# Filler matmuls on the tensor engine during the context back phase (attention jobs and expert selection)

A Trainium2 kernel in raw Bass, reviewed for correctness before it was run.

## The reference

~~~python
import jax, jax.numpy as jnp
from jax import lax
import numpy as np
D_MODEL = 1024
BATCH = 1
SEQ = 256
DEPTH = 2
GRID_W = 64
CTX_LEN = 256
CONV_CH = 256
CONV_WIDTH = 31
NAT_HEADS = 4
NAT_HEAD_DIM = 64
NAT_W = NAT_HEADS * NAT_HEAD_DIM
NAT_KH = 8
NAT_KW = 16
FNET_GROUPS = 4
FNET_GROUP_DIM = 64
FNET_W = FNET_GROUPS * FNET_GROUP_DIM
GQA_Q_HEADS = 8
GQA_KV_HEADS = 2
GQA_HEAD_DIM = 64
GQA_Q_W = GQA_Q_HEADS * GQA_HEAD_DIM
GQA_KV_W = GQA_KV_HEADS * GQA_HEAD_DIM
GQA_WINDOW = 128
GQA_BLOCK = 128
ROPE_BASE = 10000.0
PEER_HEADS = 8
PEER_N_KEYS = 128
PEER_N_EXPERTS = PEER_N_KEYS * PEER_N_KEYS
PEER_TOPK = 16
PEER_D_KEY = 256
PEER_CHUNK = 128
N_BRANCH = 4
LN_EPS = 1e-5
NEG_INF = -1e30
DEEPNORM_ALPHA = (2 * DEPTH) ** 0.25
DEEPNORM_BETA = (8 * DEPTH) ** -0.25
IN_SIZES = (2 * CONV_CH, NAT_W, NAT_W, NAT_W, FNET_W, GQA_Q_W, GQA_KV_W, GQA_KV_W, N_BRANCH * D_MODEL)
IN_TOTAL = sum(IN_SIZES)
kernel_name = "hybrid_parallel_branch_peer_diffusion_block"
def layer_norm(x, g=None, b=None):
    xf = x.astype(jnp.float32)
    mu = jnp.mean(xf, -1, keepdims=True)
    var = jnp.mean(jnp.square(xf - mu), -1, keepdims=True)
    y = (xf - mu) * lax.rsqrt(var + LN_EPS)
    if g is not None:
        y = y * g.astype(jnp.float32) + b.astype(jnp.float32)
    return y.astype(x.dtype)
def modulate(x, shift, scale):
    return layer_norm(x) * (1.0 + scale) + shift
def split_in(p):
    offs = np.cumsum(IN_SIZES)[:-1].tolist()
    return jnp.split(p, offs, axis=-1)
def to_heads(t, h):
    return t.reshape(*t.shape[:-1], h, t.shape[-1] // h)
def conformer_conv(p_conv, conv_w, conv_b, ln_g, ln_b):
    a, g = jnp.split(p_conv, 2, axis=-1)
    h = a * jax.nn.sigmoid(g)
    h = lax.conv_general_dilated(h, conv_w[:, None, :], window_strides=(1,),
                                 padding=[(CONV_WIDTH // 2, CONV_WIDTH // 2)],
                                 dimension_numbers=('NWC', 'WIO', 'NWC'),
                                 feature_group_count=CONV_CH) + conv_b
    return jax.nn.silu(layer_norm(h, ln_g, ln_b))
def fourier_mix(p_f):
    B, T, _ = p_f.shape
    h = p_f.astype(jnp.float32).reshape(B, T, FNET_GROUPS, FNET_GROUP_DIM)
    h = jnp.fft.fftn(h, axes=(1, 3), norm='ortho').real
    return h.reshape(B, T, FNET_W).astype(p_f.dtype)
def axial_rope(x, rows, cols):
    half = x.shape[-1] // 2
    quarter = half // 2
    freqs = ROPE_BASE ** (-jnp.arange(quarter, dtype=jnp.float32) / quarter)
    def rot(xa, pos):
        ang = pos.astype(jnp.float32)[:, None] * freqs
        cos = jnp.cos(ang)[None, :, None, :]
        sin = jnp.sin(ang)[None, :, None, :]
        x1, x2 = xa[..., :quarter], xa[..., quarter:]
        return jnp.concatenate([x1 * cos - x2 * sin, x1 * sin + x2 * cos], -1)
    xf = x.astype(jnp.float32)
    out = jnp.concatenate([rot(xf[..., :half], rows), rot(xf[..., half:], cols)], -1)
    return out.astype(x.dtype)
def context_attention(q, k, v):
    B, L, H, dh = q.shape
    s = jnp.einsum('blhd,bmhd->bhlm', q, k).astype(jnp.float32) * dh ** -0.5
    p = jax.nn.softmax(s, -1).astype(q.dtype)
    return jnp.einsum('bhlm,bmhd->blhd', p, v).reshape(B, L, H * dh)
def neighbourhood_attention(q, k, v, kc, vc, rpb):
    B, S, H, dh = q.shape
    rows = S // GRID_W
    kh = min(NAT_KH, rows)
    scale = dh ** -0.5
    qg = q.reshape(B, rows, GRID_W, H, dh)
    kg = k.reshape(B, rows, GRID_W, H, dh)
    vg = v.reshape(B, rows, GRID_W, H, dh)
    col = jnp.arange(GRID_W)
    cstart = jnp.clip(col - NAT_KW // 2, 0, GRID_W - NAT_KW)
    cidx = cstart[:, None] + jnp.arange(NAT_KW)[None, :]
    dc = cidx - col[:, None] + (NAT_KW - 1)
    def one_row(r):
        rstart = jnp.clip(r - kh // 2, 0, rows - kh)
        q_r = lax.dynamic_index_in_dim(qg, r, axis=1, keepdims=False)
        k_band = lax.dynamic_slice_in_dim(kg, rstart, kh, axis=1)
        v_band = lax.dynamic_slice_in_dim(vg, rstart, kh, axis=1)
        k_nb = k_band[:, :, cidx]
        v_nb = v_band[:, :, cidx]
        dr = rstart + jnp.arange(kh) - r + (NAT_KH - 1)
        bias = rpb[:, dr][:, :, dc].transpose(0, 2, 1, 3)
        s_nb = jnp.einsum('bchd,bwckhd->bhcwk', q_r, k_nb).astype(jnp.float32) * scale
        s_nb = (s_nb + bias[None].astype(jnp.float32)).reshape(B, H, GRID_W, kh * NAT_KW)
        s_ctx = jnp.einsum('bchd,blhd->bhcl', q_r, kc).astype(jnp.float32) * scale
        probs = jax.nn.softmax(jnp.concatenate([s_nb, s_ctx], -1), -1).astype(q.dtype)
        p_nb = probs[..., :kh * NAT_KW].reshape(B, H, GRID_W, kh, NAT_KW)
        p_ctx = probs[..., kh * NAT_KW:]
        return (jnp.einsum('bhcwk,bwckhd->bchd', p_nb, v_nb)
                + jnp.einsum('bhcl,blhd->bchd', p_ctx, vc))
    out = lax.map(one_row, jnp.arange(rows))
    return out.transpose(1, 0, 2, 3, 4).reshape(B, S, H * dh)
def window_gqa_latent(q, k, v, kc, vc, sink):
    B, S, _, dh = q.shape
    G = GQA_KV_HEADS
    R = GQA_Q_HEADS // G
    L = kc.shape[1]
    nb = S // GQA_BLOCK
    scale = dh ** -0.5
    qb = q.reshape(B, nb, GQA_BLOCK, G, R, dh)
    pad = ((0, 0), (GQA_BLOCK, GQA_BLOCK), (0, 0), (0, 0))
    kp = jnp.pad(k, pad).reshape(B, nb + 2, GQA_BLOCK, G, dh)
    vp = jnp.pad(v, pad).reshape(B, nb + 2, GQA_BLOCK, G, dh)
    kband = jnp.concatenate([kp[:, :-2], kp[:, 1:-1], kp[:, 2:]], axis=2)
    vband = jnp.concatenate([vp[:, :-2], vp[:, 1:-1], vp[:, 2:]], axis=2)
    qpos = jnp.arange(S).reshape(nb, GQA_BLOCK)
    kpos = jnp.arange(nb)[:, None] * GQA_BLOCK - GQA_BLOCK + jnp.arange(3 * GQA_BLOCK)[None, :]
    kp3 = kpos[:, None, :]
    valid = (jnp.abs(kp3 - qpos[:, :, None]) <= GQA_WINDOW) & (kp3 >= 0) & (kp3 < S)
    s_band = jnp.einsum('bnqgrd,bnkgd->bgrnqk', qb, kband).astype(jnp.float32) * scale
    s_band = jnp.where(valid, s_band, NEG_INF)
    s_ctx = jnp.einsum('bnqgrd,blgd->bgrnql', qb, kc).astype(jnp.float32) * scale
    s_sink = jnp.broadcast_to(sink.astype(jnp.float32).reshape(1, G, R, 1, 1, 1),
                              (B, G, R, nb, GQA_BLOCK, 1))
    probs = jax.nn.softmax(jnp.concatenate([s_band, s_ctx, s_sink], -1), -1).astype(q.dtype)
    nk = 3 * GQA_BLOCK
    out = (jnp.einsum('bgrnqk,bnkgd->bnqgrd', probs[..., :nk], vband)
           + jnp.einsum('bgrnql,blgd->bnqgrd', probs[..., nk:nk + L], vc))
    return out.reshape(B, S, GQA_Q_HEADS * dh)
def gqa_context(q, k, v, sink):
    B, L, _, dh = q.shape
    G = GQA_KV_HEADS
    R = GQA_Q_HEADS // G
    qg = q.reshape(B, L, G, R, dh)
    s = jnp.einsum('blgrd,bmgd->bgrlm', qg, k).astype(jnp.float32) * dh ** -0.5
    s_sink = jnp.broadcast_to(sink.astype(jnp.float32).reshape(1, G, R, 1, 1), (B, G, R, L, 1))
    probs = jax.nn.softmax(jnp.concatenate([s, s_sink], -1), -1)[..., :L].astype(q.dtype)
    return jnp.einsum('bgrlm,bmgd->blgrd', probs, v).reshape(B, L, GQA_Q_HEADS * dh)
def merge_branches(y_a, y_b, y_c, y_d, gate_logits, w_a, w_b, w_c, w_d, w_o):
    g = jax.nn.sigmoid(gate_logits).reshape(*gate_logits.shape[:-1], N_BRANCH, D_MODEL)
    m = (g[..., 0, :] * (y_a @ w_a) + g[..., 1, :] * (y_b @ w_b)
         + g[..., 2, :] * (y_c @ w_c) + g[..., 3, :] * (y_d @ w_d))
    return m @ w_o
def peer_ffn(u, wq, k1, k2, eu, ev):
    B, T, D = u.shape
    xs = u.reshape(-1, PEER_CHUNK, D)
    half = PEER_D_KEY // 2
    def chunk(xc):
        q = (xc @ wq).reshape(PEER_CHUNK, PEER_HEADS, 2, half)
        s1 = jnp.einsum('thd,hnd->thn', q[:, :, 0], k1).astype(jnp.float32)
        s2 = jnp.einsum('thd,hnd->thn', q[:, :, 1], k2).astype(jnp.float32)
        v1, i1 = lax.top_k(s1, PEER_TOPK)
        v2, i2 = lax.top_k(s2, PEER_TOPK)
        cand = (v1[..., :, None] + v2[..., None, :]).reshape(PEER_CHUNK, PEER_HEADS, -1)
        cidx = (i1[..., :, None] * PEER_N_KEYS + i2[..., None, :]).reshape(PEER_CHUNK, PEER_HEADS, -1)
        top_s, pos = lax.top_k(cand, PEER_TOPK)
        eidx = jnp.take_along_axis(cidx, pos, -1)
        g = jax.nn.softmax(top_s, -1).astype(xc.dtype)
        h = jax.nn.gelu(jnp.einsum('thkd,td->thk', eu[eidx], xc), approximate=False)
        return jnp.einsum('thk,thkd->td', g * h, ev[eidx])
    return lax.map(chunk, xs).reshape(B, T, D)
def setup_inputs(seed: int = 0) -> dict:
    key = jax.random.key(seed)
    ks = jax.random.split(key, 28)
    f32 = jnp.float32
    D = D_MODEL
    L = DEPTH
    def nrm(k, shape, s):
        return jax.random.normal(k, shape, f32) * s
    return {
        "x": nrm(ks[0], (BATCH, SEQ, D), 1.0),
        "c": nrm(ks[1], (BATCH, D), 1.0),
        "ctx": nrm(ks[2], (BATCH, CTX_LEN, D), 1.0),
        "c_ctx": nrm(ks[3], (D,), 1.0),
        "w_ada": nrm(ks[4], (L, D, 6 * D), D ** -0.5),
        "b_ada": nrm(ks[5], (L, 6 * D), 0.01),
        "w_in": nrm(ks[6], (L, D, IN_TOTAL), D ** -0.5),
        "b_in": nrm(ks[7], (L, IN_TOTAL), 0.01),
        "conv_w": nrm(ks[8], (L, CONV_WIDTH, CONV_CH), CONV_WIDTH ** -0.5),
        "conv_b": nrm(ks[9], (L, CONV_CH), 0.01),
        "conv_ln_g": 1.0 + nrm(ks[10], (L, CONV_CH), 0.1),
        "conv_ln_b": nrm(ks[11], (L, CONV_CH), 0.01),
        "nat_rpb": nrm(ks[12], (L, NAT_HEADS, 2 * NAT_KH - 1, 2 * NAT_KW - 1), 0.1),
        "gqa_sink": nrm(ks[13], (L, GQA_Q_HEADS), 1.0),
        "w_branch_a": nrm(ks[14], (L, CONV_CH, D), CONV_CH ** -0.5),
        "w_branch_b": nrm(ks[15], (L, NAT_W, D), NAT_W ** -0.5),
        "w_branch_c": nrm(ks[16], (L, FNET_W, D), FNET_W ** -0.5),
        "w_branch_d": nrm(ks[17], (L, GQA_Q_W, D), GQA_Q_W ** -0.5),
        "w_out": nrm(ks[18], (L, D, D), D ** -0.5 * DEEPNORM_BETA),
        "ln1_g": 1.0 + nrm(ks[19], (L, D), 0.1),
        "ln1_b": nrm(ks[20], (L, D), 0.01),
        "peer_wq": nrm(ks[21], (L, D, PEER_HEADS * PEER_D_KEY), D ** -0.5),
        "peer_k1": nrm(ks[22], (L, PEER_HEADS, PEER_N_KEYS, PEER_D_KEY // 2), (PEER_D_KEY // 2) ** -0.5),
        "peer_k2": nrm(ks[23], (L, PEER_HEADS, PEER_N_KEYS, PEER_D_KEY // 2), (PEER_D_KEY // 2) ** -0.5),
        "peer_u": nrm(ks[24], (L, PEER_N_EXPERTS, D), D ** -0.5),
        "peer_v": nrm(ks[25], (L, PEER_N_EXPERTS, D), DEEPNORM_BETA),
        "ln2_g": 1.0 + nrm(ks[26], (L, D), 0.1),
        "ln2_b": nrm(ks[27], (L, D), 0.01),
    }
def reference(x, c, ctx, c_ctx, w_ada, b_ada, w_in, b_in, conv_w, conv_b, conv_ln_g, conv_ln_b,
              nat_rpb, gqa_sink, w_branch_a, w_branch_b, w_branch_c, w_branch_d, w_out,
              ln1_g, ln1_b, peer_wq, peer_k1, peer_k2, peer_u, peer_v, ln2_g, ln2_b):
    S = x.shape[1]
    t = jnp.arange(S)
    pos_row = t // GRID_W
    pos_col = t % GRID_W
    xc = ctx
    for i in range(DEPTH):
        mod_l = (jax.nn.silu(c) @ w_ada[i] + b_ada[i])[:, None, :]
        mod_c = jax.nn.silu(c_ctx) @ w_ada[i] + b_ada[i]
        sh1_l, sc1_l, g1_l, sh2_l, sc2_l, g2_l = jnp.split(mod_l, 6, axis=-1)
        sh1_c, sc1_c, g1_c, sh2_c, sc2_c, g2_c = jnp.split(mod_c, 6, axis=-1)
        pc = modulate(xc, sh1_c, sc1_c) @ w_in[i] + b_in[i]
        c_conv, c_nq, c_nk, c_nv, c_f, c_gq, c_gk, c_gv, c_gate = split_in(pc)
        nk_c = to_heads(c_nk, NAT_HEADS)
        nv_c = to_heads(c_nv, NAT_HEADS)
        gk_c = to_heads(c_gk, GQA_KV_HEADS)
        gv_c = to_heads(c_gv, GQA_KV_HEADS)
        pl = modulate(x, sh1_l, sc1_l) @ w_in[i] + b_in[i]
        l_conv, l_nq, l_nk, l_nv, l_f, l_gq, l_gk, l_gv, l_gate = split_in(pl)
        y_a = conformer_conv(l_conv, conv_w[i], conv_b[i], conv_ln_g[i], conv_ln_b[i])
        y_b = neighbourhood_attention(to_heads(l_nq, NAT_HEADS), to_heads(l_nk, NAT_HEADS),
                                      to_heads(l_nv, NAT_HEADS), nk_c, nv_c, nat_rpb[i])
        y_c = fourier_mix(l_f)
        y_d = window_gqa_latent(axial_rope(to_heads(l_gq, GQA_Q_HEADS), pos_row, pos_col),
                                axial_rope(to_heads(l_gk, GQA_KV_HEADS), pos_row, pos_col),
                                to_heads(l_gv, GQA_KV_HEADS), gk_c, gv_c, gqa_sink[i])
        mix = merge_branches(y_a, y_b, y_c, y_d, l_gate, w_branch_a[i], w_branch_b[i],
                             w_branch_c[i], w_branch_d[i], w_out[i])
        x = layer_norm(DEEPNORM_ALPHA * x + g1_l * mix, ln1_g[i], ln1_b[i])
        ffn = peer_ffn(modulate(x, sh2_l, sc2_l), peer_wq[i], peer_k1[i], peer_k2[i], peer_u[i], peer_v[i])
        x = layer_norm(DEEPNORM_ALPHA * x + g2_l * ffn, ln2_g[i], ln2_b[i])
        if i < DEPTH - 1:
            yc_a = conformer_conv(c_conv, conv_w[i], conv_b[i], conv_ln_g[i], conv_ln_b[i])
            yc_b = context_attention(to_heads(c_nq, NAT_HEADS), nk_c, nv_c)
            yc_c = fourier_mix(c_f)
            yc_d = gqa_context(to_heads(c_gq, GQA_Q_HEADS), gk_c, gv_c, gqa_sink[i])
            mix_c = merge_branches(yc_a, yc_b, yc_c, yc_d, c_gate, w_branch_a[i], w_branch_b[i],
                                   w_branch_c[i], w_branch_d[i], w_out[i])
            xc = layer_norm(DEEPNORM_ALPHA * xc + g1_c * mix_c, ln1_g[i], ln1_b[i])
            ffn_c = peer_ffn(modulate(xc, sh2_c, sc2_c), peer_wq[i], peer_k1[i], peer_k2[i],
                             peer_u[i], peer_v[i])
            xc = layer_norm(DEEPNORM_ALPHA * xc + g2_c * ffn_c, ln2_g[i], ln2_b[i])
    return x
_drawn_inputs = setup_inputs
def setup_inputs(seed=0):
    import zlib
    import numpy as np
    out = dict(_drawn_inputs(seed))
    spreads = {}
    factors = {'b_in': 4.754,
     'conv_b': 16.24,
     'conv_ln_b': 22.208,
     'nat_rpb': 5.342,
     'gqa_sink': 8.0,
     'ln2_b': 2.857}
    for name, (base, spread) in spreads.items():
        noise = np.random.default_rng([zlib.crc32(name.encode()), seed]).standard_normal(out[name].shape)
        drawn = base * np.exp(spread * noise) if base else spread * noise
        out[name] = __import__('jax').numpy.asarray(drawn.astype(out[name].dtype))
    for name, factor in factors.items():
        out[name] = (out[name] * factor).astype(out[name].dtype)
    return out
~~~

## The kernel before

This version passed the check below.

Parts that the change does not touch are left out, as marked.

~~~python
import concourse.bass as bass
from concourse import mybir
from contextlib import ExitStack
F32 = mybir.dt.float32
BF16 = mybir.dt.bfloat16
U32 = mybir.dt.uint32
ALU = mybir.AluOpType
ACT = mybir.ActivationFunctionType
AX = mybir.AxisListType.X
D = 1024
P = 128
TOK = 256
TT = TOK // P
KD = D // P
DEPTH = 2
GRID_W = 64
ROWS = TOK // GRID_W
TAPS = 31
DH = 64
NAT_H, GQA_H = 4, 8
RPB_W = 31
NAT_DR = 15
NB = 4
HEADS, TOPK, NKEY = 8, 16, 128
SEG = 2 * HEADS
PAIR_B, PAIR_C = TOPK, TOPK + 7 * 8
PAIRS = PAIR_C + 8
LN_EPS = 1e-5
ALPHA = (2 * DEPTH) ** 0.25
SCALE = DH ** -0.5
LOWEST = -3.0e38
C_NV, C_GQ, C_GK, C_GV, C_GATE = 8, 12, 16, 17, 18
R_ADA, R_CB, R_CG, R_CLB, R_GQ, R_CW, R_L1, R_L2, R_END = 50, 98, 100, 102, 104, 108, 170, 186, 202
GRP = 4
SLOTS = 8
ZW = 63
NG = TOK // GRP
NR = NG // TT
NW = 3
LEAD = 6
TILE = 2 * D
GATE_A = TILE + 4 * P
GATE_B = TILE + 6 * P
SLOT = GATE_B
WAVE = TT * 2 * TOK + 2 * P + P + 2 * TOK
SM = 3
# ... lines 47 to 57 left out
UNITS_CV = [("T", 0, 0, ("cv", 0)), ("T", 0, 1, ("cv", 1)), ("T", 1, 0, ("cv", 2)), ("T", 1, 1, ("cv", 3))]
UNITS_Q = [("T", 2, 0, ("nq", 0)), ("T", 2, 1, ("nq", 1))]
UNITS_K = [("T", 3, 0, ("nk", 0)), ("T", 3, 1, ("nk", 1))]
UNITS_V = [("N", 4, 0, 0), ("N", 4, 0, 1)]
UNITS_F = [("N", 5, 1, 0), ("N", 5, 1, 1)]
UNITS_GQ = [("Q", 6, 0, ("gq", 0)), ("Q", 6, 1, ("gq", 1)), ("Q", 7, 0, ("gq", 2)), ("Q", 7, 1, ("gq", 3))]
UNITS_GKV = [("T", 8, 0, ("gk", 0)), ("V", 8, 1, 0), ("V", 8, 1, 1)]
ALL_UNITS = UNITS_CV + UNITS_Q + UNITS_K + UNITS_V + UNITS_F + UNITS_GQ + UNITS_GKV
KV_UNITS = UNITS_K + UNITS_V + UNITS_GKV
REST_UNITS = UNITS_CV + UNITS_Q + UNITS_F + UNITS_GQ
KV0 = Front(0, 1, KV_UNITS, False)
FL0 = Front(0, 0, ALL_UNITS, True)
FC0 = Front(0, 1, REST_UNITS, True)
FL1 = Front(1, 0, ALL_UNITS, True)
KV1 = Front(1, 1, KV_UNITS, False)
BL0 = Back(0, 0, LAT0, FL0, (8, 24))
BC0 = Back(0, 1, CTX0, FC0, None)
BL1 = Back(1, 0, LAT1, FL1, None)
OF = {LAT0: BL0, CTX0: BC0, LAT1: BL1}
ORDER = [LAT0, CTX0, LAT1]
SCRIPT = [("ada", 0, 0, 4), ("norm", KV0), ("ada", 0, 4, 8), ("front", KV0), ("norm", FL0), ("front", FL0), ("back", BL0),
# ... lines 79 to 84 left out
SHARE = {"ada": 1.0, "ln": 1.5, "unit": 0.9, "fft": 0.9, "rope": 1.2, "job": 1.2, "conv": 1.3, "gate": 1.1, "out": 0.9,
         "sum": 1.5, "rows": 2.5, "wq": 0.95, "sel": 2.5, "res": 2.0}
TILE_READY = "tile ready"
# ... lines 88 to 129 left out
JOBS = attention_jobs()
NORM_COUNTS = dict(stat=1, std=1, xn=TT)
TURN_COUNTS = dict(xnT=TT, u_ready=TT)
LN_COUNTS = {**NORM_COUNTS, **TURN_COUNTS}
BACK_COUNTS = dict(S=24, sm=24, exp=24, pn=24, ptp=24, pts=24, O=24, y=24, conv_done=1, cmean=1, csq=1, cvar=1,
# ... lines 135 to 137 left out
RES_COUNTS = dict(stat=TT, std=TT, rows2=3 * TT, y_mixed=TT, y_scaled=TT, x_new=TT)
# ... lines 139 to 147 left out
def build(nc, x, ctx, ccols, cols_c, w_ada, w_in, w_gate, w_out, w_q, w_key, b_in, nat_bias, gqa_sink, peer_uv0, peer_uv1,
          ident_c, wave_c, band_c, iota_c, strip_c, out):
    es = ExitStack()
    with es:
        def sb(name, shape, dt=F32):
            return es.enter_context(nc.sbuf_tensor(name, shape, dt))
        def sem(name):
            return es.enter_context(nc.semaphore(name))
# ... lines 156 to 171 left out
        W = sb("W", [P, NW, SLOT])
        X = sb("X", [P, 2, TT, D])
# ... lines 174 to 183 left out
        sink = sb("sink", [P, GQA_H])
        ident = sb("ident", [P, P])
        band = sb("band", [P, TT, TOK])
        iota_b = sb("iota_b", [P, TOPK], BF16)
        iota = sb("iota", [P, TOPK])
# ... lines 189 to 222 left out
        PT = part(scr, SM * 2 * TOK, [2 * TOK])
# ... lines 224 to 247 left out
        PS = es.enter_context(nc.psum_tensor("PS", [P, 8 * 512], F32))
        xrows = nc.dram_tensor("xrows", [3, TOK, 3, D], BF16, kind="Internal").ap()
# ... lines 250 to 318 left out
        def _(sp):
# ... lines 320 to 331 left out
            def ada(l, lo, hi):
                for i in range(lo, hi):
# ... lines 334 to 336 left out
                    if l == 0 and i == 7:
                        layer_rows(0)
                        sp.dma_start(X[:, 0], x[0].rearrange("(t p) d -> p t d", p=P)).then_inc(x_land[0], 16)
                        for dst, src in [(band[:, :, :], band_c), (iota[:, :], iota_c)]:
                            sp.dma_start(dst, src).then_inc(consts, 16)
                        sp.dma_start(bias[:, :, :, :], nat_bias[0]).then_inc(bias_s, 16)
# ... lines 343 to 379 left out
            def residual(f, tt):
                if f == LAT1:
                    a = at_of["residual", f]
                    sp.wait_ge(a["x_new"], a.at("x_new", tt + 1))
                    sp.dma_start(out[0, tt * P:(tt + 1) * P], X[:, 0, tt, :]).then_inc(out_s, 16)
            for dst, src in [(cc[:, :, :], ccols), (ident[:, :], ident_c), (cols[:, :, :], cols_c), (strips[:, :], strip_c)]:
                sp.dma_start(dst, src).then_inc(first, 16)
            parts = dict(ada=ada, norm=norm, front=front, back=back, residual=residual)
# ... lines 388 to 392 left out
        def _(pool):
            G = nc.gpsimd
# ... lines 395 to 484 left out
                whole = q * TOK + n
                if whole >= SLOTS:
                    pool.wait_ge(weighed, (whole - SLOTS) // GRP + 1)
                t = token(n // GRP, n % GRP)
                slot, _ = slot_of(q, n)
                pool.indirect_dma_start(ring[:, slot, :], None, (peer_uv0, peer_uv1)[b.l],
                                        bass.IndirectOffsetOnAxis(eT[:, f % 2, t:t + 1], 0)).then_inc(row_land[slot], 16)
            def ask_ahead():
                while asked[0] < min(weave.done + 1 + LEAD, weave.ready):
                    ask(asked[0])
                    asked[0] += 1
            def experts():
                while True:
                    ask_ahead()
                    yield
            weave.run(dict(ada=ada, norm=norm, front=front, back=back, residual=residual), experts(), ask_ahead)
        @block.tensor
        def _(pe):
            T = nc.tensor
            tiles = [0]
            def arrived():
                n = tiles[0]
                tiles[0] += 1
                pe.wait_ge(w_land[n % NW], 16 * (n // NW + 1))
                return n % NW
            def ada_product(l, i, pb):
                a = 24 * l + i
                s_ = arrived()
                if a >= 24:
                    pe.wait_ge(ada_c, a)
                elif a >= 2:
                    pe.wait_ge(ada_c, a - 1)
                for k in range(KD):
                    last = T.matmul(PS[32 * (k % 4):32 * (k % 4) + 32, pb * 512:pb * 512 + 2 * P], silu_c[:, k, :],
                                    W[:, s_, k * 2 * P:(k + 1) * 2 * P], start=(k < 4), stop=(k >= 4))
                last.then_inc(ada_p, 1)
            def ada_turn(l, i, cb):
                a = 24 * l + i
                pe.wait_ge(ada_c, a + 1)
                for c in range(2):
                    last = T.matmul(bank(cb, 4 * i + 2 * c, 4 * i + 2 * c + 2), stage_c[:, a % 2, c * P:(c + 1) * P],
                                    strips[:, :], start=True, stop=True)
                last.then_inc(ada_t, 1)
            def ada(l, lo, hi):
                for i in range(lo, hi):
                    ada_product(l, i, 2 + i % 2)
                    if i > lo:
                        ada_turn(l, i - 1, 4)
                    if i == hi - 1:
                        ada_turn(l, i, 4)
                    yield "ada"
            def norm(r):
                for tt in range(TT):
                    yield "ln"
            def transposes(a, normed):
                for tt in range(TT):
                    pe.wait_ge(normed["xn"], normed.at("xn", tt + 1))
                    for k in range(KD):
                        last = T.transpose(bank(2 + 2 * tt + k // 4, (k % 4) * P, (k % 4 + 1) * P),
                                           scratch[:, tt, k * P:(k + 1) * P], ident[:, :])
                    last.then_inc(a["xnT"], 1)
                    yield "ln"
            def row(at, col):
                for k in range(KD):
                    last = T.matmul(bank(at + k // 4, (k % 4) * P, (k % 4 + 1) * P),
                                    col[:, k:k + 1].to_broadcast([P, P]), ident[:, :], start=True, stop=True)
                return last
            def front(r):
                a = at_of["front", r]
                u_ = ut_of(r)
                if r is KV0:
                    pe.wait_ge(mod_s, 1)
                yield from transposes(a, at_of["norm", r])
                pe.wait_ge(a["u_ready"], a.at("u_ready", TT))
                kinds = [u[0] in "TQ" for u in r.units]
                slot = None
                def evacuated(m):
                    if kinds[m]:
                        pe.wait_ge(a["unit_act"], a.at("unit_act", sum(kinds[:m + 1])))
                    else:
                        pe.wait_ge(a["unit_dve"], a.at("unit_dve", m + 1 - sum(kinds[:m + 1])))
                for n, (kind, tile, blk, dst) in enumerate(r.units):
                    if not n or r.units[n - 1][1] != tile:
                        slot = arrived()
                    if n >= 4:
                        evacuated(n - 4)
                    for k in range(KD):
                        wk = W[:, slot, k * 2 * P:(k + 1) * 2 * P]
                        go = dict(start=(k == 0), stop=(k == KD - 1))
                        if kind in "TQ":
                            last = T.matmul(bank(2 + n % 4, 0, TOK), wk[:, blk * P:(blk + 1) * P], u_[:, k, :], **go)
                        elif kind == "N":
                            last = T.matmul(bank(2 + n % 4, 0, TOK), u_[:, k, dst * P:(dst + 1) * P], wk, **go)
                        else:
                            last = T.matmul(bank(2 + n % 4, 0, P), u_[:, k, dst * P:(dst + 1) * P], wk[:, P:2 * P], **go)
                        if k == KD // 2 - 1:
                            yield "unit"
                    last.then_inc(a["unit"], 1)
                    yield "unit"
                na, nu = sum(kinds), len(r.units)
                pe.wait_ge(a["unit_dve"], a.at("unit_dve", nu - na))
                pe.wait_ge(a["unit_act"], a.at("unit_act", na))
                if not r.own:
                    return
                assert arrived() == wave_slot[r]
                dft, dftg, rot, _ = waves(r)
                for q in range(4):
                    cs, ct = q // 2, q % 2
                    for tt in range(TT):
                        last = T.matmul(bank(2 + q, 0, TOK), nvf[r.s][:, tt, 2 * P + ct * P:2 * P + (ct + 1) * P],
                                        dft[:, tt, cs, :], start=(tt == 0), stop=(tt == TT - 1))
                    last.then_inc(a["unit"], 1)
                    if q % 2:
                        yield "fft"
                pe.wait_ge(a["unit_act"], a.at("unit_act", na + 4))
                for ct in range(2):
                    for cs in range(2):
                        last = T.matmul(bank(2 + ct, 0, TOK), dftg[:, cs, :], fs[:, cs, ct, :],
                                        start=(cs == 0), stop=(cs == 1))
                    last.then_inc(a["unit"], 1)
                yield "fft"
                pe.wait_ge(a["unit_act"], a.at("unit_act", na + 6))
                if r.s == 0:
                    for q in range(5):
                        last = T.matmul(PS[:, 2 * 512 + q * TOK:2 * 512 + (q + 1) * TOK], rot, gqk[:, q, :],
                                        start=True, stop=True)
                    last.then_inc(a["ropemm"], 1)
                    yield "rope"
                    pe.wait_ge(a["roped"], a.at("roped", 1))
                    yield "rope"
            def back(b):
                a, l, s = at_of["back", b], b.l, b.s
                nk = 4 if s == 0 else 2
                def scores(n):
                    br, h, qt = JOBS[n]
                    if n >= 2:
                        pe.wait_ge(a["sm"], a.at("sm", n - 1))
                    if br == 0:
                        o = (h % 2) * DH
                        q_ = nq[o:o + DH, h // 2, qt * P:(qt + 1) * P]
                        ks = [nkb[st][o:o + DH, h // 2, :] for st in ((0, 1) if s == 0 else (1,))]
                    else:
                        o = (h // 4) * DH
                        q_ = gqk[o:o + DH, h % 4, qt * P:(qt + 1) * P]
                        ks = [gqk[o:o + DH, 4, :], gkc[o:o + DH, :]] if s == 0 else [gkc[o:o + DH, :]]
                    for m, k_ in enumerate(ks):
                        last = T.matmul(bank(2 + n % 2, m * TOK, (m + 1) * TOK), q_, k_, start=True, stop=True)
                    last.then_inc(a["S"], 1)
                def transposed(n):
                    pe.wait_ge(a["pn"], a.at("pn", n + 1))
                    if n >= 1:
                        pe.wait_ge(a["pts"], a.at("pts", n))
                    for q in range(nk):
                        last = T.transpose(bank(4, q * P, (q + 1) * P), Sm[:, n % SM, q * P:(q + 1) * P], ident[:, :])
                    last.then_inc(a["ptp"], 1)
                def values(n):
                    br, h, qt = JOBS[n]
                    pe.wait_ge(a["pts"], a.at("pts", n + 1))
                    if n >= 1:
                        pe.wait_ge(a["y"], a.at("y", n))
                    o = (h % 2) * DH
                    for q in range(nk):
                        st = (0, 0, 1, 1)[q] if s == 0 else 1
                        if br == 0:
                            v_ = nvf[st][:, q % 2, h * DH:(h + 1) * DH]
                        else:
                            v_ = gvb[st][:, q % 2, (h // 4) * DH:(h // 4 + 1) * DH]
                        last = T.matmul(PS[o:o + DH, 5 * 512:5 * 512 + P], v_, PT[:, q * P:(q + 1) * P],
                                        start=(q == 0), stop=(q == nk - 1))
                    last.then_inc(a["O"], 1)
                scores(0)
                for n in range(len(JOBS) + 3):
                    if n + 1 < len(JOBS):
                        scores(n + 1)
                    if 2 <= n < len(JOBS) + 2:
                        transposed(n - 2)
                    if n >= 3:
                        values(n - 3)
                    if b.ada:
                        lo, hi = b.ada
                        if lo + n < hi:
                            ada_product(l, lo + n, 6 + n % 2)
                        if 1 <= n <= hi - lo:
                            ada_turn(l, lo + n - 1, 0)
                    yield "job"
                pe.wait_ge(a["conv_done"], a.at("conv_done", 1))
                for q in range(2):
                    last = T.matmul(bank(2, 0, TOK), ones[:, :], hacc[:, q, :], start=(q == 0), stop=(q == 1))
                last.then_inc(a["cmean"], 1)
                yield "conv"
                pe.wait_ge(a["csq"], a.at("csq", 1))
                for q in range(2):
                    last = T.matmul(bank(2, TOK, 2 * TOK), ones[:, :], hsq[:, q, :], start=(q == 0), stop=(q == 1))
                last.then_inc(a["cvar"], 1)
                yield "conv"
                pe.wait_ge(a["y"], a.at("y", len(JOBS)))
                pe.wait_ge(a["ya"], a.at("ya", 1))
                for j in range(KD):
                    at = 0
                    for g, kt in enumerate((2, 2, 2, 4)):
                        n = 4 * j + g
                        if g % 2 == 0:
                            slot = arrived()
                            first_kt = at
                        if n >= 4:
                            pe.wait_ge(a["merged"], a.at("merged", n - 3))
                        wg = W[:, slot, 0:TILE].rearrange("p (k b n) -> p k b n", k=KD, b=2)
                        for k in range(KD):
                            T.matmul(bank(2 + n % 4, 0, TOK), wg[:, k, g % 2, :], uT[:, k, :],
                                     start=(k == 0), stop=(k == KD - 1))
                            if k == KD // 2 - 1:
                                yield "gate"
                        for k in range(kt):
                            last = T.matmul(bank(2 + n % 4, TOK, 2 * TOK), W[:, slot, TILE + (at - first_kt + k) * P:TILE + (at - first_kt + k + 1) * P],
                                            yb[:, at + k, :], start=(k == 0), stop=(k == kt - 1))
                        at += kt
                        last.then_inc(a["gate"], 1)
                        yield "gate"
                pe.wait_ge(a["macc"], a.at("macc", KD))
                slot = None
                for n in range(KD):
                    if n % 2 == 0:
                        slot = arrived()
                    if n >= 4:
                        pe.wait_ge(a["wo_s"], a.at("wo_s", n - 3))
                    for k in range(KD):
                        last = T.matmul(bank(2 + n % 4, 0, TOK), W[:, slot, k * 2 * P + n % 2 * P:k * 2 * P + (n % 2 + 1) * P],
                                        mT[:, k, :], start=(k == 0), stop=(k == KD - 1))
                        if k == KD // 2 - 1:
                            yield "out"
                    last.then_inc(a["wo"], 1)
                    yield "out"
                pe.wait_ge(a["wo_s"], a.at("wo_s", KD))
                for tt in range(TT):
                    for k in range(KD):
                        last = T.transpose(bank(2 + 2 * tt + k // 4, (k % 4) * P, (k % 4 + 1) * P),
                                           oT[:, k, tt * P:(tt + 1) * P], ident[:, :])
                    last.then_inc(a["resT"], 1)
                    yield "sum"
                for q in range(2):
                    pe.wait_ge(a["rsum"], a.at("rsum", q + 1))
                    row(2 + 2 * q, cols[:, l, R_L1 + q * KD:R_L1 + (q + 1) * KD]).then_inc(a["rowp"], 1)
                yield "sum"
                yield "sum"
                pe.wait_ge(a["x_mid"], a.at("x_mid", TT))
                yield from transposes(a, a)
                for tt in range(TT):
                    pe.wait_ge(a["u_ready"], a.at("u_ready", tt + 1))
                    for k in range(KD):
                        last = T.transpose(bank(2 + 2 * tt + k // 4, (k % 4) * P, (k % 4 + 1) * P),
                                           uT[:, k, tt * P:(tt + 1) * P], ident[:, :])
                    last.then_inc(a["urow"], 1)
                    yield "rows"
                for u in range(21):
                    if u < 16:
                        if u % 2 == 0:
                            slot = arrived()
                        if u == 0:
                            pe.wait_ge(a["xread"], a.at("xread", 1))
                        if u >= 2:
                            pe.wait_ge(a["wo_s"], a.at("wo_s", KD + u - 1))
                        for k in range(KD):
                            last = T.matmul(bank(2 + u % 2, 0, TOK),
                                            W[:, slot, k * 2 * P + u % 2 * P:k * 2 * P + (u % 2 + 1) * P], uT[:, k, :],
                                            start=(k == 0), stop=(k == KD - 1))
                            if k == KD // 2 - 1:
                                yield "wq"
                        last.then_inc(a["wo"], 1)
                    else:
                        yield "wq"
                    if u >= 4 and (u % 4 == 1 and u < 16 or u == 16):
                        c = (u - 1) // 4 - 1 if u < 16 else 3
                        pe.wait_ge(a["wo_s"], a.at("wo_s", KD + 4 * c + 4))
                        if c == 0:
                            pe.wait_ge(a["kT_land"], a.at("kT_land", 16))
                            pe.wait_ge(a["xread"], a.at("xread", TT))
                        for tt in range(TT):
                            if c:
                                pe.wait_ge(a["sc_s"], a.at("sc_s", 2 * c - 1 + tt))
                            for j in range(4):
                                last = T.matmul(bank(4 + tt, j * P, (j + 1) * P), qT[:, c % 2, j, tt * P:(tt + 1) * P],
                                                kT[:, 4 * c + j, :], start=True, stop=True)
                            last.then_inc(a["sc_ps"], 1)
                    yield "wq"
                pe.wait_ge(a["sc_s"], a.at("sc_s", 8))
                for tt in range(TT):
                    for q in range(8):
                        for i in b.next_ada(tt, q):
                            ada_product(1, i, 2)
                            if i:
                                ada_turn(1, i - 1, 3)
                            if i == 23:
                                ada_turn(1, i, 3)
                        if q == 7:
                            pe.wait_ge(a["sel"], a.at("sel", tt + 1))
                            T.transpose(bank(4 + tt, 0, P), isel[:, 0, :], ident[:, :])
                            T.transpose(bank(4 + tt, P, 2 * P), ts[:, :, :].rearrange("p h k -> p (h k)"), ident[:, :])\
                                .then_inc(a["selT"], 1)
                            if tt == TT - 1:
                                pe.wait_ge(a["sel_s"], a.at("sel_s", 2 * TT))
                                if b.ada:
                                    pe.wait_ge(mod_s, DEPTH + 1)
                        yield "sel"
                    yield TILE_READY
            def residual(f, tt):
                a = at_of["residual", f]
                l, s = OF[f].l, OF[f].s
                r0, r1, r2 = row_banks(f, tt)
                row(r0, mod[:, l, s, 40:48]).then_inc(a["rows2"], 1)
                yield "res"
                if r1 == r0:
                    pe.wait_ge(a["y_mixed"], a.at("y_mixed", tt + 1))
                row(r1, cols[:, l, R_L2:R_L2 + KD]).then_inc(a["rows2"], 1)
                yield "res"
                pe.wait_ge(a["y_mixed"], a.at("y_mixed", tt + 1))
                if r2 == r1:
                    pe.wait_ge(a["y_scaled"], a.at("y_scaled", tt + 1))
                row(r2, cols[:, l, R_L2 + KD:R_L2 + 2 * KD]).then_inc(a["rows2"], 1)
                pe.wait_ge(a["x_new"], a.at("x_new", tt + 1))
                yield "res"
            def experts():
                for q, f in enumerate(ORDER):
                    b = OF[f]
                    a = at_of["back", b]
                    def weigh(g):
                        pe.wait_ge(w_s, q * NG + g + 1)
                        at = g % NR
                        if at == 0 and (q or g):
                            pe.wait_ge(y_out, 2 * q + g // NR)
                        for h in range(2):
                            for k in range(GRP):
                                slot, _ = slot_of(q, g * GRP + k)
                                last = T.matmul(PS[k * NR:(k + 1) * NR, (6 + h) * 512:(7 + h) * 512],
                                                zcol[:, g % 2, k, NR - 1 - at:2 * NR - 1 - at],
                                                ring[:, slot, D + h * 512:D + (h + 1) * 512],
                                                start=(at == 0), stop=(at == NR - 1))
                        last.then_inc(weighed, 1)
                    for n in range(TOK):
                        g, k = n // GRP, n % GRP
                        whole = q * TOK + n
                        if n == 0:
                            pe.wait_ge(a["sel_s"], a.at("sel_s", 2))
                        if k == 0:
                            pe.wait_ge(xr_land[g % 2], 16 * (q * NG // 2 + g // 2 + 1) * GRP)
                        if whole:
                            pe.wait_ge(dotted, whole - (1 if n and x_bank(q, n) != x_bank(q, n - 1) else 0))
                        for h in range(2):
                            last = T.matmul(bank(x_bank(q, n) + h), onesb[32 * k:32 * k + 3, :],
                                            xr[32 * k:32 * k + 3, g % 2, h * 512:(h + 1) * 512], start=True, stop=True)
                        last.then_inc(xb_s, 1)
                        if k == 0 and g % NR:
                            weigh(g - 1)
                        if k == GRP - 1 and g % NR == NR - 1:
                            weigh(g)
                        yield
            pe.wait_ge(first, 16 * 4)
            pe.wait_ge(set_up, 6)
            pe.wait_ge(silu_s, 1)
            woven["pe"] = Weave()
            woven["pe"].run(dict(ada=ada, norm=norm, front=front, back=back, residual=residual), experts())
        @block.scalar
        def _(act):
            A = nc.scalar.activation
            act.wait_ge(first, 16 * 4)
            act.wait_ge(set_up, 6)
            A(silu_c[:, :, 0:2], cc[:, :, :], ACT.Silu).then_inc(silu_s, 1)
            def ada_copy(l, i, pb):
                a = 24 * l + i
                act.wait_ge(ada_p, a + 1)
                if a >= 2:
                    act.wait_ge(ada_t, a - 1)
                A(stage_c[:, a % 2, :], bank(pb, 0, 2 * P), ACT.Copy).then_inc(ada_c, 1)
            def ada(l, lo, hi):
                for i in range(lo, hi):
                    ada_copy(l, i, 2 + i % 2)
                    yield "ada"
            def norm(r):
                for tt in range(TT):
                    if tt == 0:
                        spread(at_of["norm", r], 0, TT)
                    yield "ln"
            def spread(a, n, tiles):
                act.wait_ge(a["stat"], a.at("stat", n + 1))
                A(sd[:, 0:tiles], mv[:, 0:tiles, 1:2].rearrange("p t a -> p (t a)"), ACT.Sqrt, bias=eps[:, 0:1])\
                    .then_inc(a["std"], 1)
            def modulate(a, l, s, u_, shift, scale):
                if shift:
                    spread(a, 1, TT)
                act.wait_ge(mod_s, mod_count(l, shift > 0))
                for tt in range(TT):
                    act.wait_ge(a["xnT"], a.at("xnT", tt + 1))
                    for k in range(KD):
                        last = A(u_[:, k, tt * P:(tt + 1) * P], bank(2 + 2 * tt + k // 4, (k % 4) * P, (k % 4 + 1) * P),
                                 ACT.Identity, scale=mod[:, l, s, scale + k:scale + k + 1],
                                 bias=mod[:, l, s, shift + k:shift + k + 1])
                    last.then_inc(a["u_ready"], 1)
                    yield "ln"
            def front(r):
                a, l, s = at_of["front", r], r.l, r.s
                yield from modulate(a, l, s, ut_of(r), 0, 8)
                dst_of = {"cv": lambda j: cv[:, j, :], "nq": lambda j: nq[:, j, :], "nk": lambda j: nkb[s][:, j, :],
                          "gq": lambda j: gqk[:, j, :], "gk": lambda j: gqk[:, 4, :] if s == 0 else gkc[:, :]}
                for n, (kind, tile, blk, dst) in enumerate(r.units):
                    yield "unit"
                    if kind in "TQ":
                        col = R_GQ + dst[1] if kind == "Q" else 2 * tile + blk
                        act.wait_ge(a["unit"], a.at("unit", n + 1))
                        fn = ACT.Sigmoid if dst[0] == "cv" and dst[1] >= 2 else ACT.Identity
                        A(dst_of[dst[0]](dst[1]), bank(2 + n % 4, 0, TOK), fn, bias=cols[:, l, col:col + 1])\
                            .then_inc(a["unit_act"], 1)
                    yield "unit"
                if not r.own:
                    return
                nu = len(r.units)
                for q in range(4):
                    act.wait_ge(a["unit"], a.at("unit", nu + q + 1))
                    A(fs[:, q // 2, q % 2, :], bank(2 + q, 0, TOK), ACT.Copy).then_inc(a["unit_act"], 1)
                    if q % 2:
                        yield "fft"
                for q in range(2):
                    act.wait_ge(a["unit"], a.at("unit", nu + 4 + q + 1))
                    A(yb[:, 4 + q, :], bank(2 + q, 0, TOK), ACT.Copy).then_inc(a["unit_act"], 1)
                yield "fft"
                if s == 0:
                    yield "rope"
                    yield "rope"
            def back(b):
                a, l, s = at_of["back", b], b.l, b.s
                w = 2 * TOK if s == 0 else TOK
                def exps(n):
                    br, h, qt = JOBS[n]
                    q = n % 2
                    act.wait_ge(a["sm"], a.at("sm", n + 1))
                    last = A(Sm[:, n % SM, 0:w], Sm[:, n % SM, 0:w], ACT.Exp, bias=st8[:, q, 1:2], accum_out=st8[:, q, 2:3])
                    if br:
                        last = A(st8[:, q, 3:4], sink[:, h:h + 1], ACT.Exp, bias=st8[:, q, 1:2])
                    last.then_inc(a["exp"], 1)
                def probs(n):
                    act.wait_ge(a["ptp"], a.at("ptp", n + 1))
                    if n >= 1:
                        act.wait_ge(a["O"], a.at("O", n))
                    A(PT[:, 0:w], bank(4, 0, w), ACT.Copy).then_inc(a["pts"], 1)
                def outputs(n):
                    br, h, qt = JOBS[n]
                    act.wait_ge(a["O"], a.at("O", n + 1))
                    o = (h % 2) * DH
                    A(yb[o:o + DH, (2, 6)[br] + h // 2, qt * P:(qt + 1) * P], PS[o:o + DH, 5 * 512:5 * 512 + P], ACT.Copy)\
                        .then_inc(a["y"], 1)
                for n in range(len(JOBS) + 3):
# ... lines 934 to 1047 left out
        def _(dve):
            V = nc.vector
# ... lines 1050 to 1138 left out
            def back(b):
# ... lines 1140 to 1144 left out
                def scaled(n):
# ... lines 1146 to 1151 left out
                    if s == 0:
                        m_ = bias[:, qt, h, :] if br == 0 else band[:, qt, :]
                        ch.add(V.scalar_tensor_tensor(Sm[:, n % SM, 0:TOK], bank(b_, 0, TOK), SCALE, m_, ALU.mult, ALU.add))
                        ch.link(V.tensor_scalar(Sm[:, n % SM, TOK:w], bank(b_, TOK, w), SCALE, None, ALU.mult))
# ... lines 1156 to 1351 left out
INPUTS = ["x", "ctx", "b_in", "gqa_sink"]
def shape_constants():
# ... lines 1354 to 1371 left out
    for m in range(P):
# ... lines 1373 to 1379 left out
        else:
            rot[m - quarter, m] = 1.0
    band = np.where(np.abs(t[:, None] - t[None, :]) <= 128, 0.0, -1e30)
    waves = [dft.reshape(P, -1), dftg.reshape(P, -1), rot, rope.reshape(P, -1)]
    iota = np.tile(np.arange(TOPK), (P, 1))
    strip = np.zeros((P, 2))
    strip[0::32, 0] = 1.0
    strip[1::32, 1] = 1.0
    out = dict(ident_c=np.eye(P), wave_c=np.concatenate(waves, axis=1), band_c=band.reshape(TT, P, TOK).transpose(1, 0, 2),
               iota_c=iota, strip_c=strip)
    return {k: np.ascontiguousarray(a).astype(f) for k, a in out.items()}
# ... lines 1391 to 1437 left out
def kernel(**inputs):
# ... lines 1439 to 1446 left out
    for n, a in arrays.items():
        args[n] = nc.dram_tensor("in_" + n, a.shape, mybir.dt.from_np(a.dtype), kind="ExternalInput").ap()
    out = nc.dram_tensor("out_x", (1, TOK, D), F32, kind="ExternalOutput").ap()
# ... lines 1450 to 1453 left out
~~~

## The change

The context token block leaves TensorE with thin work during its attention jobs and during expert selection, so the PE clock gate can drop back to half rate. A helper `warm(count)` issues throw-away fp32 products of `ident` and `band` into the half of PSUM bank 5 that the attention outputs do not use. Three are issued per job step and four per selection step, only when `s == 1`, so that the array stays busy and the real matmuls run at the full clock. No result of these products is read and no semaphore changes.

~~~diff
--- before.py
+++ after.py
@@ -636,8 +636,11 @@
                         pe.wait_ge(a["pts"], a.at("pts", n))
                     for q in range(nk):
                         last = T.transpose(bank(4, q * P, (q + 1) * P), Sm[:, n % SM, q * P:(q + 1) * P], ident[:, :])
                     last.then_inc(a["ptp"], 1)
+                def warm(count):
+                    for q in range(count):
+                        T.matmul(bank(5, TOK, 2 * TOK), ident[:, :], band[:, 0, :], start=True, stop=True)
                 def values(n):
                     br, h, qt = JOBS[n]
                     pe.wait_ge(a["pts"], a.at("pts", n + 1))
                     if n >= 1:
@@ -665,8 +668,10 @@
                         if lo + n < hi:
                             ada_product(l, lo + n, 6 + n % 2)
                         if 1 <= n <= hi - lo:
                             ada_turn(l, lo + n - 1, 0)
+                    if s == 1:
+                        warm(3)
                     yield "job"
                 pe.wait_ge(a["conv_done"], a.at("conv_done", 1))
                 for q in range(2):
                     last = T.matmul(bank(2, 0, TOK), ones[:, :], hacc[:, q, :], start=(q == 0), stop=(q == 1))
@@ -774,8 +779,10 @@
                             if i:
                                 ada_turn(1, i - 1, 3)
                             if i == 23:
                                 ada_turn(1, i, 3)
+                        if s == 1:
+                            warm(4)
                         if q == 7:
                             pe.wait_ge(a["sel"], a.at("sel", tt + 1))
                             T.transpose(bank(4 + tt, 0, P), isel[:, 0, :], ident[:, :])
                             T.transpose(bank(4 + tt, P, 2 * P), ts[:, :, :].rearrange("p h k -> p (h k)"), ident[:, :])\
~~~

## The check

The check is the build for the chip, then a run in the instruction-level simulator with its race detector on. The run must end, and the outputs must be finite and agree with the reference within bounds. The ways it can end:

A. it passes
B. a data race: two accesses to the same memory (SBUF, PSUM or DRAM) that nothing orders, a PSUM bank conflict among them
C. a semaphore race: a wait that different increments can meet, or an increment or clear that is not ordered with a wait and can change what the wait sees
D. deadlock or hang: instructions wait on each other for ever, whether the build finds the cycle, the simulator stops, or the run times out
E. NaN or inf turns up in an output or on the way
F. wrong values: finite, but they differ from the reference by more than the check allows
G. a read of memory that was never written or still holds another tile's data, or an access out of bounds
H. the build refuses the kernel: no space, an operand or instruction that the hardware rules do not allow, or a check of the builder such as low-precision accumulation
I. the chip stops the program with an error

## The review, before the run

The change adds PE instructions only. They carry no increment and no wait, so every count in the kernel stays as it was. What matters is which memory they touch and what orders that.

**PSUM bank 5 in the job loop (least trusted).** `warm` writes `bank(5, TOK, 2 * TOK)`: all 128 partitions, fp32 columns 256 to 511 of bank 5. `values(n)` writes `PS[o:o + DH, 5 * 512:5 * 512 + P]`, columns 0 to 127 of the same bank, and ends with `last.then_inc(a["O"], 1)`. ScalarE then runs `outputs(n)`: it waits for `O` at n + 1 and copies that region of bank 5 into `yb`.

Take PE trip n = 3. It issues `scores(4)`, `transposed(1)`, `values(0)`, then `warm(3)`. `values(0)` raises `O` to 1, which releases ScalarE's `outputs(0)`. PE goes straight into three 256-column matmuls on bank 5 with no wait. The only PE wait on `y` is in `values`, at `n >= 1`: `pe.wait_ge(a["y"], a.at("y", n))`. It first comes one trip later, after the fillers.

So ScalarE's read of bank 5 and PE's write of bank 5 are unordered. Every filler covers all four quadrants, so both values of `o` (0 and 64) overlap it in bank × quadrant. This repeats on trips 3 to 26, that is 24 times in BC0.

The columns are disjoint, so no value is overwritten. The Trainium skill's PSUM page says, however, that the collision unit is bank × quadrant, and that disjoint columns of one bank still collide between a TensorE write and a ScalarE read. The rest of the PE code keeps whole banks apart: `scores` waits `sm`, `transposed` waits `pts`, gate products wait `merged`, and `residual` waits when `r1 == r0`. No shown place relies on split columns within a bank while another engine is reading it.

**Bank 5 in selection.** Before the loop `pe.wait_ge(a["sc_s"], a.at("sc_s", 8))` closes the score reads of banks 4 and 5. For tt = 0 the transposes go to bank 4. For tt = 1 they go to bank 5, after that step's fillers, and no filler follows. The final wait on `sel_s` closes the read. This site is safe.

**Written bits.** `start=True` clears bank 5's bits, but each `values` group is complete before a filler is issued. The next group begins with its own `start=(q == 0)`. Partial sums are safe.

**Earlier and later users of bank 5.** The front's transposes, units and FFT products are closed by `u_ready`, `unit_act` and `unit_dve` before the jobs. Later gate products rewrite the upper half with a start flag on the same in-order engine. Safe.

**Reads of `ident` and `band`.** `ident` is covered by `pe.wait_ge(first, 16 * 4)`. PE has no shown wait on `consts` for `band`. VectorE uses `band` in BL0's jobs, which the script places early, and PE waits on `sm` there. That orders the load through VectorE, provided its elided code waits on `consts`. No later write of `band` is shown.

**Shapes, dtypes and numerics.** The product is [128,128] by [128,256], fp32, inside one 2 KiB bank. The value -1e30 is finite in fp32, and products with zero are zero. The result is discarded. Safe.

**Expert banks.** The weighed sums use banks 6 and 7. `x_bank` is not shown; since the job loop uses banks 2 to 5, it should lie on 0 and 1 here.

**Deadlock and semaphores.** No new wait or increment. The fillers only delay PE.

The open question is whether the detector judges PSUM by bank or by exact bytes. If by bank, the missing wait on `y` before `warm(3)` is caught.

A 0.14, B 0.79, C 0.01, D 0.01, E 0.01, F 0.01, G 0.01, H 0.01, I 0.01

Forecast: B

## The result

The version failed with a data race.

~~~text
PsumBankConflict: PSUM bank conflict (core 0): Activation READ(PS) and the earlier PE WRITE(PS) both use PSUM bank 5, partitions 0-31, and nothing orders them: the earlier instruction is PE instruction #1966 and engine Activation is only synchronized with PE instructions through #1963. Two engines may not access one 2048-byte PSUM bank within the same 32-partition quadrant at the same time, reads included and whether or not their bytes overlap (here partitions 0-127 on PE and 0-63 on Activation): the bank is one single-ported RAM per partition and the hardware does not arbitrate. On trn2 the NEFF runs to completion and NRT reports TRAINIUM_NC_ERROR_TYPE_PSUM_COLLISION (NRT_EXEC_COMPLETED_WITH_ERR, code 1004), a colliding read can return corrupted data and a colliding Activation or DVE write is mostly dropped; measured for every pairing of a PE write, an Activation read or write and a DVE read or write in one block, clean across quadrants and across banks. Order the two with a semaphore wait, or put them on different banks. (neuron-cc's scheduler fences such pairs, in a pass concourse does not run; Tile serializes the accesses to each PSUM bank.)
Prior Instruction I-6352 :  PE Matmult out=[dt.float32@PS_set+2816:[[4096, 128], [1, 256]]] in=[dt.float32@band_set:[[512, 128], [1, 256]], dt.float32@ident_set:[[128, 128], [1, 128]]] start_tensor_calc=True stop_tensor_calc=True tile_size=(128, 128) tile_position=(0, 0) 
Current Instruction I-13703 : ACT Activation wait:S[O]>=25 out=[dt.float32@mix_set+512:[[8192, 64], [1, 128]]] in=[dt.float32@PS_set+2560:[[4096, 64], [1, 128]], 0, 1, 0] func=ActivationFunctionType.Copy  update:S[y]++1
~~~

## The repair

A later version passed the same check. Against the failing version:

~~~diff
--- before.py
+++ after.py
@@ -609,43 +609,45 @@
                         last = T.matmul(PS[:, 2 * 512 + q * TOK:2 * 512 + (q + 1) * TOK], rot, gqk[:, q, :],
                                         start=True, stop=True)
                     last.then_inc(a["ropemm"], 1)
                     yield "rope"
                     pe.wait_ge(a["roped"], a.at("roped", 1))
                     yield "rope"
             def back(b):
                 a, l, s = at_of["back", b], b.l, b.s
                 nk = 4 if s == 0 else 2
+                def warm(at, count):
+                    for q in range(count):
+                        T.matmul(bank(at, 0, TOK), ident[:, :], band[:, 0, :], start=True, stop=True)
                 def scores(n):
                     br, h, qt = JOBS[n]
                     if n >= 2:
                         pe.wait_ge(a["sm"], a.at("sm", n - 1))
+                    if s == 1:
+                        warm(2 + n % 2, 3)
                     if br == 0:
                         o = (h % 2) * DH
                         q_ = nq[o:o + DH, h // 2, qt * P:(qt + 1) * P]
                         ks = [nkb[st][o:o + DH, h // 2, :] for st in ((0, 1) if s == 0 else (1,))]
                     else:
                         o = (h // 4) * DH
                         q_ = gqk[o:o + DH, h % 4, qt * P:(qt + 1) * P]
                         ks = [gqk[o:o + DH, 4, :], gkc[o:o + DH, :]] if s == 0 else [gkc[o:o + DH, :]]
                     for m, k_ in enumerate(ks):
                         last = T.matmul(bank(2 + n % 2, m * TOK, (m + 1) * TOK), q_, k_, start=True, stop=True)
                     last.then_inc(a["S"], 1)
                 def transposed(n):
                     pe.wait_ge(a["pn"], a.at("pn", n + 1))
                     if n >= 1:
                         pe.wait_ge(a["pts"], a.at("pts", n))
                     for q in range(nk):
                         last = T.transpose(bank(4, q * P, (q + 1) * P), Sm[:, n % SM, q * P:(q + 1) * P], ident[:, :])
                     last.then_inc(a["ptp"], 1)
-                def warm(count):
-                    for q in range(count):
-                        T.matmul(bank(5, TOK, 2 * TOK), ident[:, :], band[:, 0, :], start=True, stop=True)
                 def values(n):
                     br, h, qt = JOBS[n]
                     pe.wait_ge(a["pts"], a.at("pts", n + 1))
                     if n >= 1:
                         pe.wait_ge(a["y"], a.at("y", n))
                     o = (h % 2) * DH
                     for q in range(nk):
                         st = (0, 0, 1, 1)[q] if s == 0 else 1
                         if br == 0:
@@ -663,20 +665,18 @@
                         transposed(n - 2)
                     if n >= 3:
                         values(n - 3)
                     if b.ada:
                         lo, hi = b.ada
                         if lo + n < hi:
                             ada_product(l, lo + n, 6 + n % 2)
                         if 1 <= n <= hi - lo:
                             ada_turn(l, lo + n - 1, 0)
-                    if s == 1:
-                        warm(3)
                     yield "job"
                 pe.wait_ge(a["conv_done"], a.at("conv_done", 1))
                 for q in range(2):
                     last = T.matmul(bank(2, 0, TOK), ones[:, :], hacc[:, q, :], start=(q == 0), stop=(q == 1))
                 last.then_inc(a["cmean"], 1)
                 yield "conv"
                 pe.wait_ge(a["csq"], a.at("csq", 1))
                 for q in range(2):
                     last = T.matmul(bank(2, TOK, 2 * TOK), ones[:, :], hsq[:, q, :], start=(q == 0), stop=(q == 1))
@@ -775,19 +775,19 @@
                 for tt in range(TT):
                     for q in range(8):
                         for i in b.next_ada(tt, q):
                             ada_product(1, i, 2)
                             if i:
                                 ada_turn(1, i - 1, 3)
                             if i == 23:
                                 ada_turn(1, i, 3)
                         if s == 1:
-                            warm(4)
+                            warm(4 + tt, 4)
                         if q == 7:
                             pe.wait_ge(a["sel"], a.at("sel", tt + 1))
                             T.transpose(bank(4 + tt, 0, P), isel[:, 0, :], ident[:, :])
                             T.transpose(bank(4 + tt, P, 2 * P), ts[:, :, :].rearrange("p h k -> p (h k)"), ident[:, :])\
                                 .then_inc(a["selT"], 1)
                             if tt == TT - 1:
                                 pe.wait_ge(a["sel_s"], a.at("sel_s", 2 * TT))
                                 if b.ada:
                                     pe.wait_ge(mod_s, DEPTH + 1)
~~~

## Which parts matter

Each of these was run through the same check:

- only the part of the repair at lines 618 to 618 (from `def scores(n):`) of the failing version: failed with a data race, as before
- only the part of the repair at lines 672 to 673 (from `if s == 1:`) of the failing version: passed the check

## Why

The fault is the call `warm(3)` in the job loop of `back`, together with the place it writes: `bank(5, TOK, 2 * TOK)`. Bank 5 is also where `values(n)` puts the attention output, at `PS[o:o + DH, 5 * 512:5 * 512 + P]`. ScalarE reads that output in `outputs(n)`.

**Order of events, context block, trip n = 3**

1. PE runs `values(0)`. With `s == 1`, `nk` is 2, so this is two matmuls, and the second carries `last.then_inc(a["O"], 1)`.
2. That increment releases `outputs(0)`, which waits for `a.at("O", n + 1)` and reads bank 5.
3. PE meets no wait. `b.ada` is `None` for `BC0`, so the next PE instructions are the three fillers into bank 5.
4. The first PE wait on `y` comes in trip 4, inside `values(1)`, after the fillers have been issued.

**The message against the code**

- PE writes at `PS_set+2816` = 5·512 + 256, the first filler column. ScalarE reads at `PS_set+2560` = 5·512, the first output column.
- `S[O]>=25` is 24 + 1. The latent block raises `O` 24 times, so the reader is job 0 of the context block. The read covers partitions 0-63, as an even head should with `o` = 0.
- ScalarE is synchronized through PE #1963 and the conflicting write is #1966. This fits #1963 being the last matmul of `values(0)` and #1964 to #1966 being the three fillers.

The columns are disjoint (0-127 against 256-511). The checker, however, judges by bank and 32-partition quadrant, and each filler covers all 128 partitions. By the code, the same pattern repeats on trips 3 to 26. The tool names only the first instance.

**The repair**

The deciding part is the deletion of `if s == 1:` / `warm(3)` at lines 672-673. Alone, it passed. It is a cure: in the printed code no PE write to bank 5 then stands between `values(n)` and the next wait on `y`. That run has no fillers in the job loop, so it gives up part of the change's purpose.

The inserted `def warm(at, count):` does nothing alone. The old `def warm(count):` stands further down in the same function and rebinds the name, so the same instructions are built. That run failed as before.

In the full repair, the fillers move into `scores` as `warm(2 + n % 2, 3)`. They come after `pe.wait_ge(a["sm"], a.at("sm", n - 1))` and before the score matmuls into the same bank, whose `S` increment hands the bank over. For n = 0 and 1 there is no `sm` wait, and the fillers rely on what already protects the score matmuls. This part keeps the warming; it does not remove the race.

`warm(4 + tt, 4)` is not part of the cure either. The passing partial run still had `warm(4)` writing bank 5 in the selection loop. `sc_s` at 8 precedes that loop.

**Not settled**

Nothing shown says whether the fillers keep the PE clock up or save time. A wait on `y` before `warm(3)` should also order the two accesses, at the price of holding PE back on ScalarE (not run).

## On a chip

Yes, it can do harm on a chip: the Trainium skill's PSUM page reports that a TensorE write that overlaps in time with a ScalarE read in the same bank and quadrant raises `PSUM_COLLISION` (status 1004) even at disjoint columns, and that colliding reads mostly return wrong data. Here that read fills `yb`, which feeds the branch merge. No run of this kernel on a chip is shown.

## The review in hindsight

The forecast was right, and it named the exact place. Two steps decided it. One was tracing trip 3 in PE order, "`values(0)` raises `O` to 1, which releases ScalarE's `outputs(0)`. PE goes straight into three 256-column matmuls on bank 5 with no wait." The other was refusing to let disjoint columns close the question, since the collision unit is bank × quadrant.

The review also separated the two call sites. It called the selection site safe, and the partial run that kept `warm(4)` and passed agrees.

There is one small flaw. "The only PE wait on `y` is in `values`" is not true of the printed code: after the job loop there is also `pe.wait_ge(a["y"], a.at("y", len(JOBS)))`. It does not alter the verdict, because it too comes after the fillers.

## What to carry to other kernels

When adding writes to an unused part of a PSUM bank, treat the whole bank × quadrant as the shared object: disjoint columns do not protect against another engine's read. For dead or filler work, find the semaphore wait that returns the bank to the writer, and check that the filler comes after that wait and before the increment that hands the bank on. Check too that it does not overwrite a result still to be read, and that its start flag does not clear the written bits of an accumulation group still open in that bank. Judge each call site on its own: the same helper writing the same bank raced in one loop here and passed in another, where a wait had already closed the reads.
